# A change to a kernel

A Trainium2 kernel in raw Bass. Each change is traced through the code before it is run; then its result is given, and at the end why.

## The inputs

From the reference program:

~~~python
D_MODEL = 1024
BATCH = 1
SEQ = 512
DEPTH = 2
GRID_W = 64
CTX_LEN = 256
N_EVEN = (DEPTH + 1) // 2
N_ODD = DEPTH // 2
MLA_HEADS = 8
MLA_Q_RANK = 384
MLA_KV_RANK = 256
MLA_NOPE = 64
MLA_ROPE = 32
MLA_V = 64
MLA_QK = MLA_NOPE + MLA_ROPE
GQA_HEADS = 8
GQA_KV_HEADS = 2
GQA_DIM = 64
EVEN_SPLITS = (MLA_Q_RANK, MLA_KV_RANK, MLA_ROPE, GQA_HEADS * GQA_DIM,
               GQA_KV_HEADS * GQA_DIM, GQA_KV_HEADS * GQA_DIM)
EVEN_IN = sum(EVEN_SPLITS)
EVEN_MIX = MLA_HEADS * MLA_V + GQA_HEADS * GQA_DIM
MLSTM_HEADS = 8
MLSTM_QK = 64
MLSTM_V = 128
MLSTM_CONV = 3
MLSTM_CHUNK = 64
ODD_SPLITS = (2 * MLSTM_HEADS * MLSTM_QK, MLSTM_HEADS * MLSTM_V, MLSTM_HEADS * MLSTM_V, 4 * MLSTM_HEADS)
ODD_IN = sum(ODD_SPLITS)
D_FF = 2816
FFN_CONV = 3
Q_BLOCK = 128
ROPE_THETA = 10000.0
EPS = 1e-6
HEAD_DIM = 64
ATTN_HEADS = 8
KV_HEADS = 2
Q_PER_KV = ATTN_HEADS // KV_HEADS
ATTN_WIDTH = ATTN_HEADS * HEAD_DIM
KV_WIDTH = KV_HEADS * HEAD_DIM
WINDOW = 128
BLOCK = 128
def setup_inputs(seed=0):
    out = dict(first_inputs(seed))
    for name, value in second_inputs(seed + 1).items():
        if name != "x":
            out[name + "_2"] = value
    return out
def setup_inputs(seed=0):
    import zlib
    import numpy as np
    out = dict(_drawn_inputs(seed))
    spreads = {}
    factors = {'norm1_g': 4.199,
     'norm2_g': 2.668,
     'ffn_conv_b': 8.0,
     'mla_qa_g': 8.0,
     'mla_w_qb': 2.957,
     'mla_kva_g': 8.0,
     'mla_q_g': 8.0,
     'mla_k_g': 8.0,
     'gqa_q_g': 8.0,
     'gqa_k_g': 8.0,
     'ml_conv_b': 40.434,
     'ml_out_g': 6.998,
     'b_mod_2': 3.332,
     'g_post_2': 8.046,
     'sink_2': 24.367,
     'conv_b_2': 8.0}
    for name, (base, spread) in spreads.items():
        noise = np.random.default_rng([zlib.crc32(name.encode()), seed]).standard_normal(out[name].shape)
        drawn = base * np.exp(spread * noise) if base else spread * noise
        out[name] = __import__('jax').numpy.asarray(drawn.astype(out[name].dtype))
    for name, factor in factors.items():
        out[name] = (out[name] * factor).astype(out[name].dtype)
    return out
~~~

## The kernel

This version passes the check below. Parts that the changes do not touch are left out, as marked.

~~~python
from contextlib import ExitStack
import numpy as np
import concourse.bass as bass
from concourse import mybir
F32 = mybir.dt.float32
F32R = mybir.dt.float32r
ALU = mybir.AluOpType
AF = mybir.ActivationFunctionType
AX = mybir.AxisListType.X
P = 128
D = 1024
KD = D // P
CTX, LAT = 256, 512
TOK = CTX + LAT
HEADS = 8
FF = 2816
# ... lines 17 to 24 stand in the diff
AHEAD = 3
POOL_LO = (1, 3, 5)
# ... lines 27 to 39 left out
NO_PRODUCT = ("ada", "mod", "modsum")
class Job:
    def __init__(self, kind, src, layer, k, cols, row=0, **more):
        self.kind, self.src, self.layer, self.k, self.cols, self.row = kind, src, layer, k, cols, row
        self.m = sum(c[1] for c in cols)
        self.t0 = more.pop("t0", 0)
        self.t1 = more.pop("t1", TOK)
        self.more = more
# ... lines 48 to 53 stand in the diff
    return [(c, 8), (c + 16, 8), (None, 16), (c + 8, 8), (c + 24, 8), (None, 16)]
def turned_by_pe(j):
    return j.kind == "qk" and j.src == "w_in_2" and j.layer == 1
def stream(jobs):
    return ("jobs", jobs)
# ... lines 59 to 61 left out
def mod_jobs(src, layer, blk, groups, first=0):
    return [Job("mod", src, layer, 2, [(c * 4 * P, 4 * P)], row=q * 2 * P, blk=blk, group=c, q=q)
            for c in range(first, groups) for q in range(4)]
def with_mods(main, extra):
    out, extra, due = [], list(extra), []
    for i, j in enumerate(main):
        out.append(j)
        for d in due:
# ... lines 70 to 76 stand in the diff
            if b.more["q"] == 3:
                due.append([3, Job("modsum", b.src, b.layer, 0, [], blk=b.more["blk"], group=b.more["group"])])
    assert not extra
    return out + [d[1] for d in due]
def mixed(main, extra, per=1, every=1, ahead=False):
    out, extra = [], list(extra)
    for i, j in enumerate(main):
# ... lines 84 to 86 left out
        out.append(j)
        if not ahead and i % every == every - 1:
# ... lines 89 to 96 stand in the diff
        for i in range(a, b):
# ... lines 98 to 108 stand in the diff
    ph.append(("cvec",))
    ph.append(stream(ada_jobs("ada_w", 0, 0, 0, 16)))
    ph.append(("norm", dict(id="a1", t0=0, g="norm1", gl=0, blk=0, shift=0, scale=8)))
    even = [Job("krope", "att_w_in", 0, KD, [(None, 64)] + halves_in_quadrants(640))]
    even += [Job("keep", "att_w_in", 0, KD, [(i * P, P)], dst="CQ", at=i) for i in range(3)]
# ... lines 114 to 116 left out
    base = 672
# ... lines 118 to 123 left out
    even = [Job("qk", "mla_w_qb", 0, 3, [(h * 96, 64)] + halves_in_quadrants(h * 96 + 64), dst="MQ", at=h, g="mq_g", norm="ONES", dim=96,
                rope="M", rhs="hid") for h in range(HEADS)]
    even += [Job("kh", "mla_w_kvb", 0, 2, [(h * P, 64), (None, 64)], at=h, rhs="hid", lo=3) for h in range(HEADS)]
    even += [Job("tokmaj", "mla_w_kvb", 0, 2, [(2 * i * P + 64, 64), ((2 * i + 1) * P + 64, 64)], dst="VM",
                 at=i, width=512, rhs="hid", lo=3) for i in range(4)]
# ... lines 129 to 136 stand in the diff
    odd = [Job("gates", "ml_w_in", 0, KD, [c for d in range(2) for s in range(2)
                                           for c in [(3072 + 16 * d + 8 * r + s + 2 * i, 1) for i in range(4)] + [(None, 28)]],
               which=r) for r in range(2)]
    odd += [Job("mlqk", "ml_w_in", 0, KD, [(i * P, P)], i=i, t0=CTX if i < 4 else 0) for i in range(8)]
    odd += [Job("tokmaj", "ml_w_in", 0, KD, [(D + i * P, P)], dst="MV", at=i, width=D, rhs="h") for i in range(8)]
    odd += [Job("osig", "ml_w_in", 0, KD, [(2 * D + i * P, P)], i=i, t0=CTX) for i in range(8)]
# ... lines 143 to 149 stand in the diff
    for l in range(2):
        t0 = 0 if l == 0 else CTX
        ph.append(("norm", dict(id=f"s{l}", t0=0, g="pre_g", gl=l, blk=2 + l, shift=0, scale=8)))
        s = [Job("qk", "w_in_2", l, KD, halves_apart(j * 64) + halves_apart((j + 4) * 64), dst="SQT", at=j, scale=0.125, rope="G",
# ... lines 154 to 168 left out
        rows = [(h * 64, 64) for j in range(4) for h in (j, j + 4)] + [(768, 256), (512, 256)]
# ... lines 170 to 175 left out
def staged(js):
    out, mains, seen, group = [], [], set(), None
    def emit(stage, j):
        if (stage, j) not in seen:
# ... lines 180 to 182 left out
        if j.kind not in NO_PRODUCT and mains and summed(mains[-1]):
# ... lines 184 to 192 left out
        if j.kind in ("ada", "modsum"):
# ... lines 194 to 206 left out
    late, products = [], [j for j in js if j.kind not in ("mod", "modsum")]
    for stage, j in out:
        late.append((stage, j))
        if stage == 0:
            if j.kind in ("mod", "modsum"):
                continue
            i = products.index(j)
            late += [(3 + d, products[i - 1 - d]) for d in range(2) if i > d and products[i - 1 - d].sq]
    return late + [(3 + d, products[-1 - e]) for e, d in ((0, 0), (1, 1), (0, 1)) if products[-1 - e].sq]
def numbered():
# ... lines 217 to 231 stand in the diff
                    mods += 1
                    continue
                j.n = n
# ... lines 235 to 241 stand in the diff
    return [(0, 0, LAT)] if t0 else [(0, CTX, TOK), (1, 0, CTX)]
def segs(t0):
# ... lines 244 to 250 left out
class Engine:
# ... lines 252 to 255 left out
    def wait_ge(self, sem, value):
        if value > self.seen.get(id(sem), 0):
            self.eng.wait_ge(sem, value)
            self.seen[id(sem)] = value
    def own(self):
        return self.steps.sems[self.name], self.count
    def mark(self, *key):
        self.count += 1
        self.also(*key)
        return self.steps.sems[self.name], 1
    def also(self, *key):
        if key:
            self.steps.at[key] = (self.name, self.count)
def build_program(nc, dram, step):
    phases, jobs = numbered()
# ... lines 271 to 273 left out
    LATE_SPLITS = (13, 14, 15)
    ctx = ExitStack()
    base = 16512
# ... lines 277 to 279 left out
    X = sb("X", [P, KD, TOK], 0)
# ... lines 281 to 287 left out
    T = [sb(f"T{i}", [P, TOK], 173 + 3 * i)[:, :] for i in range(6)]
# ... lines 289 to 309 left out
    CQ = sb("CQ", [P, 3, TOK], 140)
    CKV = sb("CKV", [P, 2, TOK], 149)
# ... lines 312 to 357 left out
    pairs = [ctx.enter_context(nc.psum_tensor(f"pair{i}", [P, D], F32)) for i in range(3)]
# ... lines 359 to 361 left out
    step.sems = {n: sem(n) for n in ("pe_done", "act_done", "dve_done", "pool_done")}
# ... lines 363 to 374 left out
    ringed = [j for j in jobs if j.kind != "mod"]
# ... lines 376 to 387 left out
    def attn_pairs(which):
# ... lines 389 to 407 left out
        else:
            l = int(which[3])
            t0 = 0 if l == 0 else CTX
            for qt in range(t0 // P, 6):
# ... lines 412 to 415 left out
                ks, mask = [], None
# ... lines 417 to 443 left out
        nc.scalar.activation(dst, src, AF.Ln, bias=EPSC[0:n, :], scale=1.0 / dim).then_inc(*act.mark(*(key + ("ln",))))
        act.wait_ge(*act.own())
        nc.scalar.activation(dst, dst, AF.Exp, scale=-0.5).then_inc(*act.mark(*(key)))
# ... lines 447 to 684 left out
    def gate_rows_dve(dve, V, part):
        TT, STT, TS = V.tensor_tensor, V.scalar_tensor_tensor, V.tensor_scalar
# ... lines 687 to 729 left out
    def gate_columns_dve(dve, V, part):
        if part == 0:
            dve.wait_ge(*step("wcols"))
            rows = gate_rows(pairs[2][:, 0:TOK], 6)
# ... lines 734 to 740 left out
    def mlstm_dve(dve, V):
        TT, STT, TS = V.tensor_tensor, V.scalar_tensor_tensor, V.tensor_scalar
        dve.wait_ge(*step("rb"))
        V.tensor_copy(RB, side[1][:, 0:32]).then_inc(*dve.mark("rbread"))
        def weights(i):
# ... lines 746 to 775 left out
        def mix(h):
# ... lines 777 to 794 left out
            for j in range(4):
                hx = HX[:, h, j * P:j * P + P]
                dve.wait_ge(*step("back", h, j))
                STT(hx, out_psum(0, j)[:, 0:P], rec[:, j:j + 1], hx, ALU.mult, ALU.add).then_inc(*dve.mark("mixed", h, j))
# ... lines 799 to 806 left out
        def gate(h):
            dve.wait_ge(*step("mt", h))
            STT(OS[:, h, :], side[1][:, :], par("out_g", h), OS[:, h, :], ALU.mult, ALU.mult).then_inc(*dve.mark("hmul", h))
        def low(h):
            dve.wait_ge(*step("hhi", h))
            dve.wait_ge(*step("mt", h))
            TT(LL[:, h, :], OS[:, h, :], LH[:, h, :].bitcast(F32), ALU.subtract).then_inc(*dve.mark("hmix", h))
# ... lines 814 to 827 left out
    def _(eng):
# ... lines 829 to 831 left out
        mm = nc.tensor.matmul
        state = {"hready": [], "first": False, "columns": False, "low": False, "late": None}
# ... lines 834 to 840 stand in the diff
                key = j.more["blk"], j.more["group"]
                take("side1")
# ... lines 843 to 846 left out
                        ins = mm(side[1][32 * k:32 * k + 32, 0:2 * P], ONES[:, 0:32], ACC[:, key[1] % 2, v, half * 2 * P:half * 2 * P + 2 * P],
                                 start=True, stop=True, tile_position=(0, 32 * k))
# ... lines 849 to 855 stand in the diff
                if j.more["q"] == 0:
                    pe.wait_ge(*step("cvec", 0))
                    take("side1")
                pe.wait_ge(w_loaded[s], 16 * (j.n // NRING + 1))
# ... lines 860 to 866 left out
            if j.pair is None:
# ... lines 868 to 874 stand in the diff
            lo = j.more.get("lo", 0)
            if src == "hid":
                rh, rl = DH, DL
            elif src == "hl":
                rh, rl = LH, LL
            else:
                rh, rl = HH, HL
# ... lines 882 to 888 stand in the diff
                    mm(out[0:j.m, c:e], wh[k], b, start=False, stop=False)
                    ins = mm(out[0:j.m, c:e], wl[k], a, start=False, stop=k == j.k - 1)
            if last:
                ins.then_inc(*pe.mark("mm", j.n))
                free[pr] = [("psum_read", j.n)]
        def pe_wait_rhs(j, src, k, a, b):
            if src == "hid" and j.kind == "addx":
                pe.wait_ge(*step("hid", j.layer, j.more["step"][2], k))
# ... lines 897 to 904 left out
        def sums(sq, ones, n, rows, key, wait):
# ... lines 906 to 911 left out
        def sums_of(s, first, last, key):
            mm(sum_psum(s), ONES, first, start=True, stop=False)
            mm(sum_psum(s), ONES, last, start=False, stop=True).then_inc(*pe.mark(*key))
        def sums_of_columns(s, a, b):
            for k in range(KD):
                pe.wait_ge(*step("nsq", "s1", s, k))
# ... lines 918 to 926 left out
        def norm_sums(q):
            take(2)
            pe.wait_ge(*step("nacc", q["id"], KD - 2))
            for s, a, b in lat_first(q["t0"]):
                pe.wait_ge(*step("nsq", q["id"], s, KD - 1))
                sums_of(s, T[2][:, a:b], T[1][:, a:b], ("nss", q["id"], s))
            free[2] = [("nrstd", q["id"], s, "ln") for s, a, b in lat_first(q["t0"])]
        def part_sums(q, s):
            a, b = (CTX, TOK) if s == 0 else (0, CTX)
            take(2)
            pe.wait_ge(*step("nacc", q["id"], KD - 2, s))
            pe.wait_ge(*step("nsq", q["id"], s, KD - 1))
            sums_of(s, T[2][:, a:b], T[1][:, a:b], ("nss", q["id"], s))
            free[2] = [("nrstd", q["id"], s, "ln")]
        for p in phases:
            if p[0] == "cvec":
                pe.wait_ge(consts_loaded, 16 * 4)
            elif p[0] == "jobs":
                js = p[1]
# ... lines 946 to 950 left out
                for stage, j in staged(js):
# ... lines 952 to 956 left out
                    elif stage == 0 and normed and j is held[1]:
# ... lines 958 to 969 stand in the diff
                        if state["low"] and j.kind != "ada":
# ... lines 971 to 1030 left out
            elif p[0] == "attn":
# ... lines 1032 to 1040 left out
                def scores(p):
# ... lines 1042 to 1048 left out
                    last = [None, None]
# ... lines 1050 to 1175 left out
    def _(eng):
        act = Engine(eng, "act_done", step)
        A = nc.scalar.activation
        nsplit = [0]
        def split():
            if nsplit[0] == len(ringed):
                return
            j = ringed[nsplit[0]]
            nsplit[0] += 1
            if j.kind == "ada":
                return
            act.wait_ge(w_loaded[j.n % NRING], 16 * (j.n // NRING + 1))
            c = j.k * j.m
            act.wait_ge(*act.own())
            nc.scalar.copy(WH[:, j.n % NRING, 0:c], RAW[:, j.n % NRING, 0:c]).then_inc(*act.mark("hi", j.n))
        def epilogue(j, pr):
# ... lines 1192 to 1277 left out
            elif j.kind == "gates":
                act.wait_ge(*step("mm", j.n))
                r = m["which"]
                rows = pairs[pr][:, 0:TOK]
                if r == 0:
                    act.wait_ge(*act.own())
                    A(GR[:, 0, :], rows, AF.Identity, bias=par("gate_i")).then_inc(*act.mark("psum_read", j.n))
                else:
                    act.wait_ge(*act.own())
                    A(GR[:, 1, :], rows, AF.Identity, bias=par("gate_f")).then_inc(*act.mark("psum_read", j.n))
# ... lines 1288 to 1300 left out
            elif j.kind == "yout":
# ... lines 1302 to 1305 left out
                A(T[i % 2][:, 0:n], ps, AF.Square).then_inc(*act.mark("ysq", j.layer, i))
                if i == KD - 1:
                    act.also("psq", j.layer)
# ... lines 1309 to 1320 stand in the diff
                act.wait_ge(*step("nacc", q["id"], k - 2))
            if k < KD - 1:
                if col:
                    act.wait_ge(*step("xcol", col.n))
                A(T[k % 2 if k else 2][:, 0:n], X[:, k, q["t0"]:TOK], AF.Square).then_inc(*act.mark("nsq", q["id"], k))
                return
            for s, a, b in lat_first(q["t0"]):
                if col and not (s and col.t0):
                    act.wait_ge(*step("xcol", col.n, s))
                A(T[1][:, a:b], X[:, k, q["t0"] + a:q["t0"] + b], AF.Square).then_inc(*act.mark("nsq", q["id"], s, k))
        def features_high(q, s, a, b, ks):
            t0 = q["t0"]
            for k in ks:
                t = norm_temp(q, s, k, a, b)
                act.wait_ge(*step("nmul", q["id"], s, k))
                dst = t if k in POOL_LO else HH[:, k, t0 + a:t0 + b]
                A(dst, t, AF.Identity, bias=modv(q["blk"], q["shift"] + k, s)).then_inc(*act.mark())
                if k in POOL_LO:
                    act.wait_ge(*act.own())
                    nc.scalar.copy(HH[:, k, t0 + a:t0 + b], t).then_inc(*act.mark())
                act.also("nhi", q["id"], s, k)
        def turn_halves(j):
# ... lines 1343 to 1345 left out
            if m["dst"] in ("GK", "SK") or m["at"]:
                act.wait_ge(*step("roped", [x.n for x in ringed if x.kind == "qk" and x.n < j.n][-1]))
# ... lines 1348 to 1368 left out
        def squares_of_columns(s, a, b):
            for k in range(KD):
                act.wait_ge(*step("xfin", 0, s, k))
                A(SQC[:, k, :] if s else YB[:, k, a:b], X[:, k, a:b], AF.Square).then_inc(*act.mark("nsq", "s1", s, k))
        def mlsilu(i):
# ... lines 1374 to 1377 left out
            else:
                act.wait_ge(*act.own())
# ... lines 1380 to 1385 stand in the diff
                act.wait_ge(*step("dve_end", pi))
            if p[0] == "cvec":
# ... lines 1388 to 1391 left out
                for _ in range(AHEAD):
                    split()
            elif p[0] == "jobs":
# ... lines 1395 to 1407 stand in the diff
                        if late_context(j) == 3:
                            features_high(LAST_NORM, 1, 0, CTX, range(4, KD))
# ... lines 1410 to 1422 left out
                    if stage == 3:
                        q, k = j.sq
                        if j.kind == "addx":
                            if j.src == "ffn_w_down" and k == 0:
                                act.wait_ge(*step("hidr", j.layer, FT - 1))
# ... lines 1428 to 1550 left out
            elif p[0] == "reload":
                act.wait_ge(*step("xctx_free"))
                act.wait_ge(*step("nmul", "b1", 1, KD - 1))
                act.eng.dma_start(X[:, :, 0:CTX], dram["ctx2"]).then_inc(ctx_reloaded, 16)
    @block.vector
    def _(eng):
        dve = Engine(eng, "dve_done", step)
        V = nc.vector
# ... lines 1559 to 1564 stand in the diff
            j = ringed[nsplit[0]]
            nsplit[0] += 1
            if j.kind == "ada":
                return
            dve.wait_ge(*step("hi", j.n))
            c = j.k * j.m
            dve.wait_ge(*dve.own())
            TT(WL[:, j.n % NRING, 0:c], RAW[:, j.n % NRING, 0:c], WH[:, j.n % NRING, 0:c].bitcast(F32), ALU.subtract).then_inc(*dve.mark("lo", j.n))
# ... lines 1573 to 1578 left out
        def sink_parts():
            c = PARAMS["sink"]
            left = PAR[:, c:c + 2 * HEADS]
            for n in range(2):
                V.tensor_copy(SINKR[:, n, 0:2 * HEADS], left).then_inc(*dve.mark())
                dve.wait_ge(*dve.own())
                TT(SINKF[:, n, 0:2 * HEADS], left, SINKR[:, n, 0:2 * HEADS].bitcast(F32), ALU.subtract).then_inc(*dve.mark())
# ... lines 1586 to 1589 left out
            STT(SINKF[:, 3, 0:2 * HEADS], SINKR[:, 1, 0:2 * HEADS].bitcast(F32), IDENT[:, 1:2], SINKF[:, 2, 0:2 * HEADS], ALU.mult, ALU.add).then_inc(*dve.mark())
            dve.wait_ge(*dve.own())
            V.memset(SINKF[:, 3, 2 * HEADS:2 * HEADS + 2], 0.0).then_inc(*dve.mark())
            STT(SINKR[:, 3, 0:2 * HEADS], SINKF[:, 1, 0:2 * HEADS], IDENT[:, 2:3], SINKF[:, 3, 0:2 * HEADS], ALU.mult, ALU.add).then_inc(*dve.mark())
            dve.wait_ge(*dve.own())
            V.tensor_copy(SINKR[:, 3, 2 * HEADS:2 * HEADS + 2], SINKF[:, 3, 2 * HEADS:2 * HEADS + 2]).then_inc(*dve.mark("sinks"))
        def taps(dst, ps, t0, w0, w2, key):
            for a, b in conv_halves(t0):
                dve.wait_ge(*dve.own())
                STT(dst[:, a + 1:b], ps[:, a:b - 1], w0, dst[:, a + 1:b], ALU.mult, ALU.add).then_inc(*dve.mark())
                dve.wait_ge(*dve.own())
                STT(dst[:, a:b - 1], ps[:, a + 1:b], w2, dst[:, a:b - 1], ALU.mult, ALU.add).then_inc(*dve.mark())
            dve.also(*key)
        def epilogue(j, pr):
# ... lines 1604 to 1628 left out
            elif j.kind == "addx" and "part" in m:
                dve.wait_ge(*step("mm", j.n))
                x = X[:, m["col"], j.t0:j.t1]
                STT(x, pairs[pr][:, 0:j.t1 - j.t0], modv(m["blk"], m["gate"] + m["col"], m["part"]), x, ALU.mult, ALU.add).then_inc(*dve.mark("psum_read", j.n))
            elif j.kind == "addx":
                dve.wait_ge(*step("mm", j.n))
                for s, a, b in lat_first(j.t0):
                    x = X[:, m["col"], j.t0 + a:j.t0 + b]
                    STT(x, pairs[pr][:, a:b], modv(m["blk"], m["gate"] + m["col"], s), x, ALU.mult, ALU.add).then_inc(*dve.mark("xcol", j.n, s))
# ... lines 1638 to 1643 left out
            elif j.kind == "cc":
# ... lines 1645 to 1648 left out
                TT(CV[:, i, 0:n], CV[:, i, 0:n], ps, ALU.mult).then_inc(*dve.mark("psum_read", j.n))
                w = [par("sc_w", (l * 3 + t) * 2 + i) for t in range(3)]
                dve.wait_ge(*dve.own())
                TS(Y[:, i, 0:n], CV[:, i, 0:n], w[1], par("sc_b", l * 2 + i), ALU.mult, ALU.add).then_inc(*dve.mark())
                taps(Y[:, i, :], CV[:, i, :], j.t0, w[0], w[2], ("yconv", l, i))
            elif j.kind == "bc":
                dve.wait_ge(*step("mm", j.n))
                dve.wait_ge(*dve.own())
                TT(Y[:, m["at"], 0:n], Y[:, m["at"], 0:n], ps, ALU.mult).then_inc(*dve.mark("psum_read", j.n))
                dve.also("ymul", j.layer, m["at"])
            elif j.kind == "gc":
                dve.wait_ge(*step("psum_read", j.n))
                dve.wait_ge(*dve.own())
                TT(Y[:, m["at"], 0:n], Y[:, m["at"], 0:n], T[m["at"]][:, 0:n], ALU.mult).then_inc(*dve.mark("ydone", j.layer, m["at"]))
            elif j.kind == "yout":
# ... lines 1664 to 1667 left out
                elif i < KD - 1:
                    dve.wait_ge(*dve.own())
                    TT(T[2][:, 0:n], T[2][:, 0:n], T[i % 2][:, 0:n], ALU.add).then_inc(*dve.mark("pacc", j.layer, i))
        def accumulate(q, k, col):
            n = TOK - q["t0"]
# ... lines 1673 to 1683 stand in the diff
                dve.wait_ge(*dve.own())
                TT(T[2][:, 0:n], T[2][:, 0:n], T[k % 2][:, 0:n], ALU.add).then_inc(*dve.mark("nacc", q["id"], k))
        def add_post(l, k, s, a, b):
# ... lines 1687 to 1690 left out
            TT(x, x, YB[:, k, a:b], ALU.add).then_inc(*dve.mark("xfin", l, s, k))
        def mod_block(j):
# ... lines 1693 to 1704 left out
            for k in range(2):
                for v in range(2):
# ... lines 1707 to 1709 left out
                    else:
                        dve.wait_ge(*step("msum", j.b if k else j.b - 1, 1 - k, v))
                        STT(acc, w, c, acc, ALU.mult, ALU.add).then_inc(*dve.mark("msum", j.b, k, v))
# ... lines 1713 to 1715 left out
        def norm_scales(q):
            dve.wait_ge(*step("mod", q["blk"], q["scale"] + KD - 1))
            g = PAR[:, PARAMS[q["g"]] + q["gl"] * KD:PARAMS[q["g"]] + (q["gl"] + 1) * KD]
            for s in range(2):
# ... lines 1720 to 1725 stand in the diff
                dve.wait_ge(*step("hlo", q["id"], s, k - 4))
            dve.wait_ge(*dve.own())
            STT(t, X[:, k, t0 + a:t0 + b], AB[:, s, k:k + 1], T[3][:, a:b], ALU.mult, ALU.mult).then_inc(*dve.mark("nmul", q["id"], s, k))
        def feature_low(q, s, a, b, k):
            if k in POOL_LO:
                return
            t0, t = q["t0"], norm_temp(q, s, k, a, b)
            dve.wait_ge(*step("nhi", q["id"], s, k))
            STT(HL[:, k, t0 + a:t0 + b], t, modv(q["blk"], q["shift"] + k, s), HH[:, k, t0 + a:t0 + b].bitcast(F32), ALU.add, ALU.subtract).then_inc(*dve.mark("hlo", q["id"], s, k))
        def low_feature(name, k):
            src, g, at = (CQ, "qa_g", 0) if name == "cq" else (CKV, "kva_g", 3)
            dve.wait_ge(*step("lrstd", name))
            dve.wait_ge(*dve.own())
            STT(src[:, k, :], src[:, k, :], par(g, k), low_root[name], ALU.mult, ALU.mult).then_inc(*dve.mark())
            dve.wait_ge(*dve.own())
            V.tensor_copy(DH[:, at + k, :], src[:, k, :]).then_inc(*dve.mark())
            dve.wait_ge(*dve.own())
            TT(DL[:, at + k, :], src[:, k, :], DH[:, at + k, :].bitcast(F32), ALU.subtract).then_inc(*dve.mark("low", at + k))
        def scale_stage(j):
            m = j.more
            if j.kind == "modsum":
# ... lines 1747 to 1750 left out
                for t in range(2):
                    got = pairs[2][:, t * P:t * P + P].rearrange("p (s h x) -> p h s x", s=2, h=2)[:, :, :, 0]
                    to = MOD[:, c:c + 8].rearrange("p (h t s) -> p h t s", h=2, t=2)[:, :, t, :]
                    TT(to, got, PAR[:, b + t:b + t + 3:2].unsqueeze(2).to_broadcast([P, 2, 2]), ALU.add).then_inc(*dve.mark())
# ... lines 1755 to 1757 left out
            if j.kind == "ada":
# ... lines 1759 to 1764 left out
                V.tensor_reduce(to, strips, AX, ALU.add).then_inc(*dve.mark())
# ... lines 1766 to 1784 left out
            elif j.kind == "kh":
# ... lines 1786 to 1790 left out
                TT(MK[64:128, m["at"], :], KR[64:128, :], R[64:128, :], ALU.mult).then_inc(*dve.mark("kready", j.n))
        def rope_stage(j):
# ... lines 1793 to 1797 left out
            if j.kind == "krope" or j.more["rope"] == "M":
                t = (RT_GQ if j.kind == "krope" else RT_MQ)[:, :]
                dve.wait_ge(*dve.own())
                TT(t[64:96, :], x[96:128, :], sin[96:128, :], ALU.mult).then_inc(*dve.mark())
                TT(t[96:128, :], x[64:96, :], sin[64:96, :], ALU.mult).then_inc(*dve.mark())
                dve.wait_ge(*dve.own())
                TT(x[64:128, :], x[64:128, :], cos[64:128, :], ALU.mult).then_inc(*dve.mark())
                dve.wait_ge(*dve.own())
                TT(x[64:128, :], x[64:128, :], t[64:128, :], ALU.add).then_inc(*dve.mark("roped", j.n))
# ... lines 1807 to 1810 left out
            TT(x, x, cos, ALU.mult).then_inc(*dve.mark())
            TT(t, side[0][:, :] if turned_by_pe(j) else t, sin, ALU.mult).then_inc(*dve.mark("rotread", j.n))
            dve.wait_ge(*dve.own())
            TT(x, x, t, ALU.add).then_inc(*dve.mark("roped", j.n))
        dve.wait_ge(consts_loaded, 16 * 4)
        for pi, p in enumerate(phases):
# ... lines 1817 to 1819 left out
            if p[0] == "cvec":
# ... lines 1821 to 1827 left out
                    TS(par(name), par(name), float(dim ** -0.5), None, ALU.mult).then_inc(*dve.mark())
                sink_parts()
# ... lines 1830 to 1840 stand in the diff
                        if summed(j) or j.kind == "tokmaj":
                            side_jobs = [x for x in js[:i] if x.alt == j.alt and (summed(x) or x.kind == "tokmaj")]
                            last = side_jobs[-1] if side_jobs else None
                            step.at[("sqfree", j.n)] = step.at.get(("ss" if summed(last) else "vturn", last.n), ("dve_done", 0)) if last else ("dve_done", 0)
                            step.at[("ssfree", j.n)] = step.at[("sqfree", j.n)]
# ... lines 1846 to 1865 stand in the diff
                            V.tensor_copy(BAND[:, 1:3, :], CONST[:, 5:7, :]).then_inc(*dve.mark())
                            V.tensor_copy(BAND[:, 3, :], ONES).then_inc(*dve.mark("band", f"win{j.layer}"))
# ... lines 1868 to 1870 left out
                        if late_context(j) == 2:
                            dve.wait_ge(*step("nrstd", "s1", 1))
# ... lines 1873 to 1897 left out
                    if stage == 0 and j.kind == "mod":
                        mod_block(j)
                    if stage == 1:
                        scale_stage(j)
# ... lines 1902 to 1908 stand in the diff
                if nxt and nxt[0] == "attn":
                    dve.also("attn_free", nxt[1])
                    dve.also("ready", nxt[1])
            elif p[0] == "norm":
# ... lines 1913 to 1918 left out
                for s, a, b in lat_first(t0)[1 if q["id"] in SPLIT_NORMS else 0:1 if q["id"] == "s1" else 2]:
                    dve.wait_ge(*step("nrstd", q["id"], s))
# ... lines 1921 to 2035 left out
    def _(eng):
        pool = Engine(eng, "pool_done", step)
        for p in phases:
# ... lines 2039 to 2045 left out
            elif p[0] == "attn":
                w = p[1]
                prs = attn_pairs(w)
                if w == "even":
                    last = max(i for i, x in enumerate(prs) if not x["split"])
# ... lines 2051 to 2071 left out
            elif p[0] == "jobs":
                for j in p[1]:
                    if j.kind == "val":
                        i, n, at = j.more["i"], TOK - j.t0, j.more["at"]
                        pool.wait_ge(*step("val", j.layer, i))
# ... lines 2077 to 2082 left out
    def _(eng):
        sp = Engine(eng, "sp", step)
        eng.dma_start(PAR[:], dram["params"]).then_inc(consts_loaded, 16)
        eng.dma_start(CONST[:], dram["consts"]).then_inc(consts_loaded, 16)
        for j in jobs:
            c = j.k * j.m
            src = dram["w"][offs[j]:offs[j] + P * c].rearrange("(p c) -> p c", p=P)
            if j.kind == "mod":
                if j.b == 0:
                    sp.wait_ge(*step("pv", "even", len(attn_pairs("even")) // 2 - 1))
                if j.more["blk"] == 2 and j.more["group"] == 0 and j.more["q"] == 0:
                    sp.wait_ge(*step("hmix", HEADS - 1))
                    sp.wait_ge(*step("mt", HEADS - 1))
                    sp.wait_ge(*step("hhi", HEADS - 1))
                if j.b >= 4:
                    sp.wait_ge(*step("modread", j.b - 4))
# ... lines 2099 to 2105 stand in the diff
                eng.dma_start(X[:], dram["x"]).then_inc(consts_loaded, 16)
        for k in range(KD):
            sp.wait_ge(*step("xfin", 1, 0, k))
            eng.dma_start(dram["out"][k * P:(k + 1) * P, :], X[:, k, CTX:TOK]).then_inc(stored, 16)
        eng.wait_ge(stored, 16 * KD)
    ctx.close()
    step.known = True
def rope_rows(dim, n_freq):
    inv = np.float32(10000.0) ** (-np.arange(n_freq, dtype=np.float32) / np.float32(n_freq))
    t = np.arange(LAT)
    row, col = (t // 64).astype(np.float32), (t % 64).astype(np.float32)
# ... lines 2117 to 2134 left out
    for o, rows, sign in ((64, np.r_[0:8, 16:24], 1.0), (96, np.r_[8:16, 24:32], -1.0)):
# ... lines 2136 to 2150 left out
def lay_out(x):
# ... lines 2152 to 2161 left out
    for name, src in (("norm1", "norm1_g"), ("norm2", "norm2_g"), ("ada_b", "ada_b"), ("mod_b", "b_mod_2"),
                      ("ffn_w", "ffn_conv_w"), ("ffn_b", "ffn_conv_b"), ("qa_g", "mla_qa_g"), ("kva_g", "mla_kva_g"),
                      ("ml_w", "ml_conv_w"), ("ml_b", "ml_conv_b"), ("out_g", "ml_out_g"), ("pre_g", "g_pre_2"),
                      ("post_g", "g_post_2"), ("sc_w", "conv_w_2"), ("sc_b", "conv_b_2")):
        put(name, columns(x[src]))
    for name, src in (("mq_g", "mla_q_g"), ("mk_g", "mla_k_g")):
# ... lines 2168 to 2174 left out
    gate = np.asarray(x["ml_gate_b"]).reshape(4, HEADS)
# ... lines 2176 to 2182 left out
    jobs = numbered()[1]
    parts = []
# ... lines 2185 to 2202 left out
    def tokens(a):
        return np.asarray(a)[0].T.reshape(KD, P, -1).transpose(1, 0, 2)
    both = np.concatenate([tokens(x["ctx"]), tokens(x["x"])], 2)
    return dict(w=w, params=par, consts=consts, rope=rope, x=np.ascontiguousarray(both),
                ctx2=np.ascontiguousarray(tokens(x["ctx_2"])), dft_lat=dft["dft_lat"], dft_ctx=dft["dft_ctx"], dft_w=dw)
def tensors(nc, arrays):
    dram = {n: nc.dram_tensor(f"in_{n}", a.shape, F32, kind="ExternalInput").ap() for n, a in arrays.items()}
    dram["out"] = nc.dram_tensor("out_x", (D, LAT), F32, kind="ExternalOutput").ap()
# ... lines 2211 to 2215 left out
    step = Steps()
# ... lines 2217 to 2221 left out
~~~

## The check

Each version is built for the chip and then run in the instruction-level simulator with its race detector on. The run must end, and the outputs must be finite and agree with the reference within bounds. A version can fail by a data race, a semaphore race, a deadlock, NaN or inf, wrong values, a read of memory that it has not written, or a refusal by the build. The simulator fills memory that was never written with NaN and refuses most reads of bytes that still belong to an earlier tile.

## Change 1, to the kernel above

~~~diff
--- before.py
+++ after.py
@@ -17,8 +17,8 @@
 FT = FF // P
 GROUPS = [(0, 4), (4, 10), (10, 16), (16, 22)]
 SPLIT_NORMS = ("a2", "b1")
-SUMS_AFTER = 0
-FEATURES_AT = {2: (0, 1), 3: (2,), 4: (3, 4), 5: (5,), 6: (6, 7)}
+WHOLE = 4
+FEATURES_AT = {5: (0, 1), 6: (2, 3), 7: (4, 5, 6, 7)}
 EPS = 1e-6
 MASKED = -1e30
 NRING = 4
@@ -48,6 +48,9 @@
         self.n = None
         self.sq = None
         self.pair = None
+        self.weights = more.pop("weights", self)
+        self.last_use = self
+        self.weights.last_use = self
 def halves_apart(c):
     return [(c, 16), (c + 32, 16), (c + 16, 16), (c + 48, 16)]
 def halves_in_quadrants(c):
@@ -70,7 +73,7 @@
             d[0] -= 1
         if due and due[0][0] == 0:
             out.append(due.pop(0)[1])
-        room = j.kind == "val" or (j.kind == "gate" and (j.more["i"] % 2 or j.more["g"] == 0)) or (j.kind == "addx" and "part" not in j.more and (j.more["col"] % 2 or (j.layer == 0 and j.more["step"][2] < 3)))
+        room = j.kind == "val" or (j.kind == "gate" and (j.more["i"] % 2 or j.more["g"] == 0)) or (j.kind == "addx" and not j.more["ends"] and (j.more["col"] % 2 or (j.layer == 0 and j.more["step"][2] < 3)))
         if room and extra:
             b = extra.pop(0)
             out.append(b)
@@ -89,8 +92,10 @@
             out += extra[:per]
             extra = extra[per:]
     return out + extra
-def token_parts():
-    return [dict(part=0, t0=CTX), dict(part=1, t0=0, t1=CTX)]
+def in_parts(product):
+    latent = [product(m, part=0, t0=CTX) for m in range(WHOLE, KD)]
+    return [product(m) for m in range(WHOLE)] + latent + [
+        product(j.more["col"], part=1, t1=CTX, weights=j) for j in latent]
 def ffn_jobs(layer, t0):
     out = []
     for g, (a, b) in enumerate(GROUPS):
@@ -98,11 +103,9 @@
             out.append(Job("gate", "ffn_w_up", layer, KD, [(i * P, P)], t0=t0, i=i, g=g, at=i - a))
             out.append(Job("val", "ffn_w_up", layer, KD, [(FF + i * P, P)], t0=t0, i=i, g=g, at=i - a))
         def down(m, **tokens):
-            out.append(Job("addx", "ffn_w_down", layer, b - a, [(m * P, P)], row=a * P, base=t0, col=m,
-                           blk=layer, gate=40, rhs="hid", step=("down", layer, g, m), **tokens))
-        for part in token_parts() if b == FT and t0 == 0 else [dict(t0=t0)]:
-            for m in range(KD):
-                down(m, **part)
+            return Job("addx", "ffn_w_down", layer, b - a, [(m * P, P)], row=a * P, base=t0, col=m,
+                       blk=layer, gate=40, rhs="hid", ends=b == FT and t0 == 0, step=("down", layer, g, m), **tokens)
+        out += in_parts(down) if b == FT and t0 == 0 else [down(m, t0=t0) for m in range(KD)]
     return out
 def plan():
     ph = []
@@ -129,8 +132,8 @@
     ph.append(stream(mixed(even, ada_jobs("ada_w", 0, 0, 28, 40), 1, ahead=True)))
     ph.append(("attn", "even"))
     rows = [(0, 512)] + [(512 + h * 64, 64) for j in range(4) for h in (j, j + 4)]
-    ph.append(stream([Job("addx", "att_w_out", 0, KD, [(m * P, P)], rows=rows, col=m, blk=0, gate=16, rhs="h",
-                          step=("attout", m), **part) for part in token_parts() for m in range(KD)]))
+    ph.append(stream(in_parts(lambda m, **more: Job("addx", "att_w_out", 0, KD, [(m * P, P)], rows=rows, col=m, blk=0, gate=16,
+                                                    rhs="h", ends=True, step=("attout", m), **more))))
     ph.append(("norm", dict(id="a2", t0=0, g="norm2", gl=0, blk=0, shift=24, scale=32)))
     ph.append(stream(with_mods(ffn_jobs(0, 0), mod_jobs("ada_w", 0, 0, 12, 10) + mod_jobs("ada_w", 1, 1, 12))))
     ph.append(("norm", dict(id="b1", t0=0, g="norm1", gl=1, blk=1, shift=0, scale=8)))
@@ -143,7 +146,7 @@
     ph.append(stream(odd))
     ph.append(("mlstm",))
     ph.append(stream([Job("addx", "ml_w_out", 0, KD, [(m * P, P)], col=m, blk=1, gate=16, rhs="hl", t0=CTX,
-                          step=("mlout", m)) for m in range(KD)]))
+                          ends=True, step=("mlout", m)) for m in range(KD)]))
     ph.append(("norm", dict(id="b2", t0=CTX, g="norm2", gl=1, blk=1, shift=24, scale=32)))
     ph.append(("reload",))
     ph.append(stream(with_mods(ffn_jobs(1, CTX), mod_jobs("w_mod_2", 0, 2, 6) + mod_jobs("w_mod_2", 1, 3, 6))))
@@ -217,15 +220,21 @@
     ph = plan()
     for a, p in zip(ph, ph[1:]):
         if p[0] == "norm" and a[0] == "jobs":
-            parts = 2 if p[1]["id"] in SPLIT_NORMS else 1
-            last = a[1][3:3 + KD] if p[1]["id"] == "a1" else [j for j in a[1] if j.kind not in NO_PRODUCT][-KD * parts:]
+            last = a[1][3:3 + KD] if p[1]["id"] == "a1" else [j for j in a[1] if j.kind not in NO_PRODUCT][-KD:]
+            if p[1]["id"] in SPLIT_NORMS:
+                last = [j for j in a[1] if j.kind == "addx" and j.more["ends"]]
             for k, j in enumerate(last):
-                j.sq = (p[1], k % KD)
+                j.sq = (p[1], j.more["col"] if p[1]["id"] in SPLIT_NORMS else k)
     n = alt = mods = 0
+    shared = 10000
     for p in ph:
         if p[0] == "jobs":
             for j in p[1]:
                 if j.kind == "modsum":
+                    continue
+                if j.weights is not j:
+                    j.n = shared
+                    shared += 1
                     continue
                 if j.kind == "mod":
                     j.b = mods
@@ -235,7 +244,11 @@
                 n += 1
                 j.alt = alt % 2
                 alt += j.kind != "ada"
-    return ph, [j for p in ph if p[0] == "jobs" for j in p[1] if j.kind != "modsum"]
+    return ph, [j for p in ph if p[0] == "jobs" for j in p[1] if j.kind != "modsum" and j.weights is j]
+def second_use(j):
+    return j.weights is not j
+def held_back(j):
+    return j.last_use is not j and j.more["col"] > WHOLE
 def conv_halves(t0):
     return [(0, LAT)] if t0 else [(0, CTX), (CTX, TOK)]
 def lat_first(t0):
@@ -834,7 +847,7 @@
         def take(bank):
             for key in free.pop(bank, []):
                 pe.wait_ge(*step(*key))
-        def job(j, tokens=None, last=True):
+        def job(j, tokens=None, last=True, ks=None):
             if j.kind == "mod":
                 return
             if j.kind == "modsum":
@@ -849,7 +862,7 @@
                 ins.then_inc(*pe.mark("strips", *key))
                 free["side1"] = [("arow",) + key]
                 return
-            s = j.n % NRING
+            s = j.weights.n % NRING
             wh, wl = ([t[:, s, k * j.m:(k + 1) * j.m] for k in range(j.k)] for t in (WH, WL))
             if j.kind == "ada":
                 half, round = j.more["q"] // 2, j.more["q"] % 2
@@ -868,7 +881,7 @@
                 j.pair = uses[0] % 2
                 uses[0] += 1
                 take(j.pair)
-                pe.wait_ge(*step("lo", j.n))
+                pe.wait_ge(*step("lo", j.weights.n))
             pr = j.pair
             out = pairs[pr]
             src = j.more.get("rhs", "h")
@@ -882,7 +895,7 @@
             off = 0 if src == "hl" else j.t0 - j.more.get("base", 0)
             n = j.t1 - j.t0
             for c, e in tokens or [(c, min(n, c + 512)) for c in range(0, n, 512)]:
-                for k in range(j.k):
+                for k in ks or range(j.k):
                     pe_wait_rhs(j, src, k + lo, j.t0 + c, j.t0 + e)
                     a, b = rh[:, lo + k, off + c:off + e], rl[:, lo + k, off + c:off + e]
                     mm(out[0:j.m, c:e], wh[k], a, start=k == 0, stop=False)
@@ -958,12 +971,19 @@
                         job(j, [(512, TOK), (CTX, 512)], last=False)
                         for x in held:
                             job(x, [(0, CTX)])
+                    elif stage == 0 and j.kind == "addx" and j.src == "ffn_w_down" and j.more["col"] < 2:
+                        job(j, ks=range(j.k - 1), last=False)
+                        if j.more["col"] == 0:
+                            first_down = j
+                        else:
+                            for x in (first_down, j):
+                                job(x, ks=[j.k - 1])
                     elif stage == 0:
                         if state["columns"] and j not in held:
                             sums_of_columns(1, 0, CTX)
                             state["columns"] = False
                         job(j)
-                        if j.sq and j.more.get("part") == 1 and j.sq[1] == SUMS_AFTER:
+                        if second_use(j) and j.sq[1] == WHOLE:
                             part_sums(j.sq[0], 0)
                         if j.n == FIRST_SUMS:
                             norm_sums(FIRST_NORM)
@@ -1309,12 +1329,14 @@
                 A(YB[:, i, 0:n], ps, AF.Copy, scale=1.0).then_inc(*act.mark("psum_read", j.n))
         def square(q, k, col=None):
             if q["id"] in SPLIT_NORMS:
-                s = col.more["part"]
-                if k >= 3:
-                    act.wait_ge(*step("nacc", q["id"], k - 2, s))
+                for s in (0, 1) if k < WHOLE else (col.more["part"],):
+                    if k >= 3:
+                        act.wait_ge(*step("nacc", q["id"], k - 2, s))
                 act.wait_ge(*step("xcol", col.n))
                 dst = T[1] if k == KD - 1 else T[k % 2 if k else 2]
-                A(dst[:, col.t0:col.t1], X[:, k, col.t0:col.t1], AF.Square).then_inc(*act.mark("nsq", q["id"], s, k))
+                A(dst[:, col.t0:col.t1], X[:, k, col.t0:col.t1], AF.Square).then_inc(*act.mark())
+                for s in (0, 1) if k < WHOLE else (col.more["part"],):
+                    act.also("nsq", q["id"], s, k)
                 return
             n = TOK - q["t0"]
             if k >= 3:
@@ -1380,6 +1402,7 @@
                 A(LK[:, i - 4, :], T[i % 2], AF.Silu).then_inc(*act.mark("mlsilu", i))
         act.wait_ge(consts_loaded, 16 * 4)
         uses = [0]
+        late_split = False
         for pi, p in enumerate(phases):
             act.also("act_end", pi)
             if p[0] in ("norm", "lownorm", "attn", "mlstm", "post") and (p[0] != "norm" or p[1]["id"] not in ("s1",) + SPLIT_NORMS):
@@ -1395,13 +1418,19 @@
                 js = p[1]
                 for stage, j in staged(js):
                     if stage == 0 and j.kind != "mod":
-                        if j.kind != "modsum" and j.n not in LATE_SPLITS:
+                        if j.kind != "modsum" and j.n not in LATE_SPLITS and not second_use(j) and not held_back(j):
                             split()
-                        if j.sq and j.more.get("part") == 1:
+                        if j.kind not in NO_PRODUCT and late_split:
+                            split()
+                            late_split = False
+                        if second_use(j):
                             q, k = j.sq
-                            if k == SUMS_AFTER + 1:
+                            if k == WHOLE + 1:
                                 norm_root(q, 0, CTX, TOK)
                             features_high(q, 0, CTX, TOK, FEATURES_AT.get(k, ()))
+                            if k in (WHOLE + 1, KD - 1):
+                                split()
+                                late_split = k == KD - 1
                         if late_context(j) == 2:
                             norm_root(LAST_NORM, 1, 0, CTX)
                             features_high(LAST_NORM, 1, 0, CTX, range(0, 4))
@@ -1559,6 +1588,7 @@
         TT, STT, TS = V.tensor_tensor, V.scalar_tensor_tensor, V.tensor_scalar
         nsplit = [0]
         uses = [0]
+        late_split = False
         def split():
             if nsplit[0] == len(ringed):
                 return
@@ -1673,11 +1703,14 @@
             if k == KD - 1:
                 return
             if q["id"] in SPLIT_NORMS:
-                s, c = col.more["part"], slice(col.t0, col.t1)
-                dve.wait_ge(*step("nsq", q["id"], s, k))
+                parts, c = (0, 1) if k < WHOLE else (col.more["part"],), slice(col.t0, col.t1)
+                for s in parts:
+                    dve.wait_ge(*step("nsq", q["id"], s, k))
                 if k:
                     dve.wait_ge(*dve.own())
-                    TT(T[2][:, c], T[2][:, c], T[k % 2][:, c], ALU.add).then_inc(*dve.mark("nacc", q["id"], k, s))
+                    TT(T[2][:, c], T[2][:, c], T[k % 2][:, c], ALU.add).then_inc(*dve.mark())
+                    for s in parts:
+                        dve.also("nacc", q["id"], k, s)
                 return
             dve.wait_ge(*step("nsq", q["id"], k))
             if k:
@@ -1720,6 +1753,10 @@
                 c = modcol(q["blk"]) + 2 * q["scale"] + s
                 dve.wait_ge(*dve.own())
                 STT(AB[:, s, :], MOD[:, c:c + 2 * KD - 1:2], 1.0, g, ALU.add, ALU.mult).then_inc(*dve.mark())
+        def norm_feature(q, k):
+            feature(q, 0, CTX, TOK, k)
+            if k >= 2:
+                feature_low(q, 0, CTX, TOK, k - 2)
         def feature(q, s, a, b, k):
             t0, t = q["t0"], norm_temp(q, s, k, a, b)
             if k - 4 in POOL_LO:
@@ -1830,11 +1867,16 @@
                 dve.also("xready", "a1")
             elif p[0] == "jobs":
                 js = p[1]
+                products = [j for j in js if j.kind not in NO_PRODUCT]
+                summed_early = []
                 for stage, j in staged(js):
                     if stage == 0 and j.kind not in ("mod", "modsum"):
                         i = js.index(j)
-                        if j.n not in LATE_SPLITS[:-1]:
+                        if j.n not in LATE_SPLITS[:-1] and not second_use(j) and not held_back(j):
                             split()
+                        if j.kind not in NO_PRODUCT and late_split:
+                            split()
+                            late_split = False
                         if j.n == LATE_SPLITS[-1] + 1:
                             split()
                         j.pair_dve = uses[0] % 2
@@ -1846,20 +1888,28 @@
                             side_jobs = [x for x in side_jobs if summed(x)]
                             last = side_jobs[-1] if side_jobs else None
                             step.at[("rfree", j.n)] = step.at.get(("kready" if last.kind == "kh" else "scaled", last.n), ("dve_done", 0)) if last else ("dve_done", 0)
-                        if j.sq and j.more.get("part") == 1:
-                            if j.sq[1] == 0:
-                                norm_scales(j.sq[0])
-                            for k in FEATURES_AT.get(j.sq[1], ()):
-                                if k == 0:
-                                    dve.wait_ge(*step("nrstd", j.sq[0]["id"], 0))
-                                feature(j.sq[0], 0, CTX, TOK, k)
-                                if k >= 2:
-                                    feature_low(j.sq[0], 0, CTX, TOK, k - 2)
-                            if j.sq[1] == KD - 1:
-                                feature_low(j.sq[0], 0, CTX, TOK, KD - 2)
-                                feature_low(j.sq[0], 0, CTX, TOK, KD - 1)
+                        if second_use(j):
+                            q, k = j.sq
+                            if k == WHOLE + 1:
+                                dve.wait_ge(*step("nrstd", q["id"], 0))
+                            for f in FEATURES_AT.get(k, ())[0:2]:
+                                norm_feature(q, f)
                         epilogue(j, uses[0] % 2)
                         uses[0] += j.kind != "ada"
+                        if j.sq and j.more.get("part") == 0 and j.sq[1] == KD - 1:
+                            norm_scales(j.sq[0])
+                            before = products[products.index(j) - 1]
+                            accumulate(*before.sq, before)
+                            summed_early.append(before)
+                        if second_use(j):
+                            if k in (WHOLE + 1, KD - 1):
+                                split()
+                                late_split = k == KD - 1
+                            for f in FEATURES_AT.get(k, ())[2:]:
+                                norm_feature(q, f)
+                            if k == KD - 1:
+                                feature_low(q, 0, CTX, TOK, KD - 2)
+                                feature_low(q, 0, CTX, TOK, KD - 1)
                         if j.kind == "silu" and (j.more["dst"], j.more["at"]) == ("GA", 3):
                             dve.wait_ge(*step("hlo", f"s{j.layer}", 1, POOL_LO[-1]))
                             V.tensor_copy(BAND[:, 0, :], IDENT).then_inc(*dve.mark())
@@ -1902,7 +1952,8 @@
                     if stage == 2:
                         rope_stage(j)
                     if stage == 4:
-                        accumulate(*j.sq, j)
+                        if j not in summed_early:
+                            accumulate(*j.sq, j)
                 nxt = phases[pi + 1] if pi + 1 < len(phases) else None
                 if nxt and nxt[0] == "norm":
                     dve.also("xready", nxt[1]["id"])
@@ -2099,7 +2150,7 @@
                 eng.dma_start(MODW[:, j.b % 4].rearrange("p k c -> p (k c)"), src).then_inc(mod_loaded[j.b % 4], 16)
                 continue
             if j.n >= NRING:
-                sp.wait_ge(*step("mm", j.n - NRING))
+                sp.wait_ge(*step("mm", ringed[j.n - NRING].last_use.n))
             eng.dma_start(RAW[:, j.n % NRING, 0:c], src).then_inc(w_loaded[j.n % NRING], 16)
             if j.n == 1:
                 eng.dma_start(TR[:], dram["rope"]).then_inc(consts_loaded, 16)
~~~

### Trace

1. Hunks, in order.
- Constants: `WHOLE = 4`, and `FEATURES_AT = {5: (0, 1), 6: (2, 3), 7: (4, 5, 6, 7)}`.
- `Job`: `weights` and `last_use`.
- `with_mods`: tests `ends` instead of `part`.
- `in_parts`, `ffn_jobs`, attention output: 4 whole columns, 4 latent columns, then the 4 context halves on the same weights.
- `ml_w_out` jobs: the `ends` key.
- `numbered`: `sq` by column; second uses numbered from 10000 and left out of `jobs`.
- `second_use`, `held_back`: new tests.
- PE: `ks`, ring slot taken from `weights`, last k of the first two down products delayed, sums at column 4.
- ACT `square`: marks both parts when k < 4. ACT loop: splits moved.
- DVE: `accumulate`, `norm_feature`, early sum of column 6, splits moved, features cut in two around the epilogue.
- SP: a slot is reloaded after `last_use`.

2. Objects. `more.pop("weights", self)` works on the dict that `self.more` holds, so no stray key remains. A plain job has `last_use` itself; a latent job gets its context half. `down` is called at once inside each `g`, so its closure over `a` and `b` is current. All addx jobs reached by `with_mods` come from `ffn_jobs`, which sets `ends`. Room exists in the same places as before, so `assert not extra` sees the same count. Second uses get no `alt`. The reads of `x.alt` stand under `summed(j) or j.kind == "tokmaj"`; mod jobs in the feed-forward stream already carried no `alt` either, and no tokmaj job is in the two changed streams. The body of `summed` is left out.

3. Sequence of the attention output stream. Call the products W0..W3, L4..L7, C4..C7, with weights n0..n0+7. `staged` puts stage 3 of product i-1 and stage 4 of product i-2 after stage 0 of product i. So after L7 come (3,L6),(4,L5); after C4, (3,L7),(4,L6); after C5, (3,C4),(4,L7); after the last, (3,C7),(4,C6),(4,C7).

4. Does the early sum break the order of T[2]? At L7, DVE runs `accumulate(*before.sq, before)` for column 6, before (4,L5) adds column 5. PE waits `nacc` 6 and `nsq` 7. `nsq` 7 is written by a square that first waited for `nacc` 5, since `k - 2` is 5. Both sums are therefore in T[2] before `sums_of`. DVE at L7 needs `nsq` 6; ACT gives it at (3,L6), which waits for `nacc` 4, done after L6. The later (4,L6) is skipped through `summed_early`. Safe.

5. Squares of whole columns. k=3 waits `nacc` 1 for both parts. L4 waits `nacc`(2,0) and C4 waits `nacc`(2,1), both set by the one whole addition. `mark()` followed by `also` records the same count. C7 overwrites the context columns of T[1] after `nacc`(5,1). Ordered. The mark of `xcol` for a job with `part` is in lines left out.

6. Ring on ACT. `AHEAD` is 3 and `NRING` is 4. Stage 0 of product n splits n+3: W0 splits n0+3, W1 n0+4, W3 n0+6, L4 (column 4, not above `WHOLE`, so not held back) n0+7. L5, L6, L7 and C4 split nothing. C5 splits n0+8, whose load waits for `mm` of C4. C7 splits n0+9. The next stream's first product splits n0+10 and, by `late_split`, n0+11. That is three ahead again, so the count balances.

7. Slot safety. `ringed[j.n - NRING].last_use.n` for n0+8 is C4's number, so RAW and the halves of L4 stay until C4 has read them. A reload of live weights does not occur.

8. Features at C5 and C6. DVE at C5: waits `nrstd`, does features 0 and 1, epilogue, then split n0+8. ACT at C5: `norm_root`, highs 0 and 1, then split n0+8. Highs 0 and 1 need `nmul` 0 and 1, which DVE issues before its split. No cycle. C6: DVE features 2, low 0, 3; ACT highs 2 and 3; no split in either. No cycle.

9. C7 on ACT, in program order: `features_high(q, 0, CTX, TOK, FEATURES_AT.get(k, ()))` with ks (4, 5, 6, 7), each starting with `act.wait_ge(*step("nmul", q["id"], s, k))`; only then `split()`, which marks `("hi", n0+9)`.

10. C7 on DVE, in program order: `FEATURES_AT.get(k, ())[0:2]` gives features 4 and 5; the epilogue; then `split()`, which begins with `dve.wait_ge(*step("hi", j.n))`; only then `[2:]`, features 6 and 7, whose STT marks `nmul` 6 and 7.

11. Does the pair close? ACT passes highs 4 and 5 and stops at `nmul` 6. DVE passes features 4 and 5 and the epilogue, and stops at `hi` n0+9. `nmul` 6 stands behind DVE's stop, and `hi` n0+9 stands behind ACT's stop. Each sequencer runs its own stream in order, so neither can step past its wait; the Trainium skill's page on debugging hangs names unsatisfiable semaphore waits as a cause.

12. Could DVE's split counter lag, so that its split at C7 asks for n0+8, already marked? Its initial splits and part of the late ones are in lines left out. Suppose it ran two ahead: L4 would split n0+6, and L5, L6, L7 and C4 split nothing, so `lo` of n0+7 would first be made after the epilogue of C5. PE waits for `lo` of L7 before L7, and so before C5, whose `mm` that epilogue needs. That also hangs, and earlier. Three ahead gives the cycle of step 11; a larger lead asks for a still later `hi`. Every count ends in a wait that nothing meets.

13. Remaining places. The PE `ks` split starts only at `k == 0` and issues the last k for both columns into their own pairs, in a later phase than the hang. Its `hid` producers are mostly in lines left out.

14. Weighing. No earlier data hazard was found on the printed lines. The cycle at C7 of the attention output does not depend on timing, and the phase for `a2` comes before the same pattern for `b1`. The forecast is that the run stops with ACT waiting for `nmul` 6 and DVE waiting for `hi`, a deadlock.

Verdict before the run: it deadlocks (chance of passing: 4 in 100).

### Result

The version deadlocked.

~~~text
DeadlockException: Deadlock detected!
simulate(): machine quiescent with 45 timeline(s) still parked — deadlock:
  core 0 I-14766: parked on SemWait { wait: SyncWait { sync_type: semaphore, id: 102, ant_name: Some("dve_done"), wait_mode: sem_ge_imm, wait_value: Some(595), wait_reg: None }, receive_overhead_ns: 8 }
  core 0 I-18446: parked on SemWait { wait: SyncWait { sync_type: semaphore, id: 101, ant_name: Some("act_done"), wait_mode: sem_ge_imm, wait_value: Some(480), wait_reg: None }, receive_overhead_ns: 11 }
  core 0 I-22431: parked on SemWait { wait: SyncWait { sync_type: semaphore, id: 101, ant_name: Some("act_done"), wait_mode: sem_ge_imm, wait_value: Some(487), wait_reg: None }, receive_overhead_ns: 35 }
  core 0 I-22917: parked on SemWait { wait: SyncWait { sync_type: semaphore, id: 100, ant_name: Some("pe_done"), wait_mode: sem_ge_imm, wait_value: Some(439), wait_reg: None }, receive_overhead_ns: 0 }
  core 0 I-3084: parked on SemWait { wait: SyncWait { sync_type: semaphore, id: 102, ant_name: Some("dve_done"), wait_mode: sem_ge_imm, wait_value: Some(596), wait_reg: None }, receive_overhead_ns: 29 }
[cut]
~~~

## Trying a fix

Steps 9 to 11 found it. The message, cut and naming no engines, fits: likely ACT waits `dve_done` 595, `nmul` 6, and DVE `act_done` 480, `hi` n0+9. ACT's uncut `features_high` call set it off. ACT must split between highs 5 and 6, keeping DVE's order.

~~~diff
--- before.py
+++ after.py
@@ -1428,8 +1428,9 @@
                             if k == WHOLE + 1:
                                 norm_root(q, 0, CTX, TOK)
-                            features_high(q, 0, CTX, TOK, FEATURES_AT.get(k, ()))
+                            features_high(q, 0, CTX, TOK, FEATURES_AT.get(k, ())[0:2])
                             if k in (WHOLE + 1, KD - 1):
                                 split()
                                 late_split = k == KD - 1
+                            features_high(q, 0, CTX, TOK, FEATURES_AT.get(k, ())[2:])
                         if late_context(j) == 2:
                             norm_root(LAST_NORM, 1, 0, CTX)
~~~

ACT now marks `hi` n0+9 after highs 4 and 5, which DVE's first two features feed. DVE then splits and marks `nmul` 6 and 7. The load of n0+9 needs only C5's `mm`. Both `a2` and `b1` use this line, and the number of splits is unchanged. The remaining risk is a fault that the stop hid: the delayed last k of the down products, the early sum, or temporaries in left-out lines. Those orders look sound where printed. Chance of passing: 84 in 100.

The patched version passed the check.

The run confirms the cut on ACT: the cycle is gone, and the run names no second fault; the patched version was not run on a chip. The patch cures the fault and gives up no part of the change, only ACT's highs 6 and 7 ahead of its split. "ACT must split between highs 5 and 6" is too strong: with DVE's order kept, ACT's split may stand anywhere before high 6, ahead of highs 4 and 5 too; and moving DVE's features 6 and 7 ahead of its `split()` would also open the cycle. Neither was run. Tying 595 and 480 to `nmul` 6 and `hi` guesses at left-out lines.

## Why change 1 failed

The rule is in the code: two waits, each for a mark that stands behind the other in its own engine's program order, are never met. The Trainium skill's architecture page gives each engine its own stream, synchronized only by semaphores, so a chip would hang too (not run).

Before the change both engines split at the head of each product of these two streams, ahead of the features.

The trace in hindsight. The forecast of the trace was right, and steps 9 to 11 decided it. Recounted, the splits of step 6 hold: five at W0 to L4, one each at C5 and C7, one late, eight for eight weights. Step 12 rested on left-out lines about DVE's initial lead and reasoned by cases; the patched version changes only ACT's order and passes, which fits a lead of three. The message names neither the keys nor the norm; step 14's `nmul` 6 and the `a2` phase follow from the printed orders with a lead of three. The passing run leaves the early sum and the ring reuse without a reported fault.

To carry over. When a change moves a split or a feature step on one engine, write out both engines' order of marks and waits for the same product, especially where a list is cut on one engine and not on the other.
